# A change to a kernel

A Trainium2 kernel in raw Bass. Each change is traced through the code before it is run; then its result is given, and at the end why.

## The inputs

From the reference program:

~~~python
D_MODEL = 1024
BATCH = 1
SEQ = 512
DEPTH = 2
HEAD_DIM = 64
ATTN_HQ = 8
ATTN_HKV = 2
ATTN_GROUP = ATTN_HQ // ATTN_HKV
WINDOW = 128
ATTN_BLOCK = 128
ROT_DIM = HEAD_DIM // 4
ROPE_THETA = 500000.0
DN_H = 4
DN_DK = 64
DN_DV = 64
DN_CONV = 4
DN_CHUNK = 64
CV_GROUPS = 4
CV_C = CV_GROUPS * HEAD_DIM
CV_K = 31
ATTN_QW = ATTN_HQ * HEAD_DIM
ATTN_KVW = ATTN_HKV * HEAD_DIM
DN_KW = DN_H * DN_DK
DN_VW = DN_H * DN_DV
D_MIX = ATTN_QW + DN_VW + CV_C
IN_SIZES = (ATTN_QW, ATTN_KVW, ATTN_KVW, DN_KW, DN_KW, DN_VW, DN_H, DN_H, DN_VW, 2 * CV_C)
N_IN = ATTN_QW + 2 * ATTN_KVW + 2 * DN_KW + 2 * DN_VW + 2 * DN_H + 2 * CV_C
D_FF = 2816
N_EXPERTS = 8
TOP_K = 2
D_FF_EXPERT = 1024
N_DENSE = (DEPTH + 1) // 2
N_MOE = DEPTH // 2
EPS = 1e-6
kernel_name = 'hymba_style_swa_deltanet_conformer_moe_adaln'
~~~

The reference program's inputs, by name, type and shape:

~~~text
x: float32 [1, 512, 1024]
c: float32 [1, 1024]
positions: int32 [1, 512]
ada_w: float32 [2, 2, 1024, 3072]
ada_b: float32 [2, 2, 3072]
norm_mix_g: float32 [2, 1024]
norm_ffn_g: float32 [2, 1024]
w_in: float32 [2, 1024, 2312]
attn_sinks: float32 [2, 8]
dn_conv_w: float32 [2, 4, 768]
dn_a_log: float32 [2, 4]
dn_dt_bias: float32 [2, 4]
dn_norm_g: float32 [2, 64]
cv_dw_w: float32 [2, 31, 256]
cv_dw_b: float32 [2, 256]
cv_ln_g: float32 [2, 256]
cv_ln_b: float32 [2, 256]
w_out: float32 [2, 1024, 1024]
ffn_w_gate: float32 [1, 1024, 2816]
ffn_w_up: float32 [1, 1024, 2816]
ffn_w_down: float32 [1, 2816, 1024]
router_w: float32 [1, 1024, 8]
router_b: float32 [1, 8]
moe_w_gate: float32 [1, 8, 1024, 1024]
moe_w_up: float32 [1, 8, 1024, 1024]
moe_w_down: float32 [1, 8, 1024, 1024]
final_norm_g: float32 [1024]
~~~

## The kernel

This version passes the check below. Parts that the changes do not touch are left out, as marked.

~~~python
import numpy as np
import concourse.bass as bass
from concourse import mybir
from contextlib import ExitStack
F32 = mybir.dt.float32
F32R = mybir.dt.float32r
I32 = mybir.dt.int32
ALU = mybir.AluOpType
ACT = mybir.ActivationFunctionType
AX = mybir.AxisListType
P = 128
D = 1024
S = 512
DC = D // P
# ... lines 15 to 22 left out
D_FF = 2816
FC = D_FF // P
NE = 8
FE = 1024 // P
N_IN_TILES = 18
EPS = 1e-6
NEG = -1.0e30
Q0, K0, V0, DQ, DK, DV, DZ, CA, CB = 0, 4, 5, 6, 8, 10, 12, 14, 16
C_COLS = {}
_at = 0
# ... lines 33 to 39 stand in the diff
P_COLS = {}
_at = 0
for _n, _w in (("adab", 96), ("ng", 4 * DC), ("fg", DC), ("c", DC), ("wba", DEPTH * DC * 8), ("dtb", DEPTH),
# ... lines 43 to 47 left out
N_PAR = _at
T_IN = [0, 70 + 16]
T_OUT = [18, 70 + 16 + 18]
# ... lines 51 to 64 stand in the diff
        lo, hi = C_COLS[name]
        c[:a.shape[0], lo:hi] = a.reshape(a.shape[0], hi - lo)
    p = np.arange(P)
# ... lines 68 to 90 left out
    put("reset", np.tile((np.arange(S) % 64 != 0) * 1.0, (P, 1)))
# ... lines 92 to 100 left out
    put("invf", np.where(d < ROT, inv[d % (ROT // 2)], 0.0)[:, None])
    put("rotm", (d < ROT)[:, None] * 1.0)
    put("nrotm", (d >= ROT)[:, None] * 1.0)
# ... lines 104 to 111 stand in the diff
            return stack.enter_context(nc.sbuf_tensor(name, [P] + shape, dt))
        sems = {}
        def sem(name):
            if name not in sems:
                sems[name] = ctx.enter_context(nc.semaphore(name))
            return sems[name]
# ... lines 118 to 120 left out
        hhi = sb("hhi", [DC, S], F32R)
        hlo = sb("hlo", [DC, S], F32R)
# ... lines 123 to 125 left out
        mod = sb("mod", [96])
        sclg = sb("sclg", [4, DC])
        small = sb("small", [256])
        cosb = sb("cosb", [S])
        sinb = sb("sinb", [S])
        rstd = sb("rstd", [S])
        with ExitStack() as room:
            scr = sb("scr", [17 * 1024], stack=room)
            proj = sb("proj", [N_IN_TILES, S], stack=room)
# ... lines 135 to 140 left out
        with ExitStack() as room:
            ghi = sb("ghi", [FC, S], F32R, stack=room)
            glo = sb("glo", [FC, S], F32R, stack=room)
# ... lines 144 to 154 stand in the diff
            lo, hi = C_COLS[name]
            return cst[0:rows, lo:hi]
        def PR(name, n=0, w=1, rows=P):
# ... lines 158 to 188 left out
        ROTT = unit(6, 3)[:, 0:5 * S].rearrange("p (c s) -> p c s", c=5)
# ... lines 190 to 195 left out
        def _(sp):
            sp.dma_start(cst[:], consts).then_inc(sem("inputs_in"), 16)
            sp.dma_start(par[:], params).then_inc(sem("inputs_in"), 16)
            sp.dma_start(x[:], xT.rearrange("(c p) s -> p c s", p=P)).then_inc(sem("inputs_in"), 16)
            sp.dma_start(posi[:], pos.partition_broadcast(P)).then_inc(sem("inputs_in"), 16)
            def load_ada(i, j, first=False):
                if not first:
                    sp.wait_ge(sem("ada_acc"), 4 * i + j - 3)
# ... lines 204 to 207 left out
            for j in range(2):
                sp.dma_start(raw[:, j, 0:DC * P], w8[j, :, :]).then_inc(sem(f"tile_in{j}"), 16)
# ... lines 210 to 212 left out
            def load_tile(src, n, slot, g, width):
                sp.wait_ge(sem("lo_ready"), g - 1)
                sp.dma_start(raw[:, slot, 0:width], src[bass.ds(n, 1), :, :].rearrange("a p n -> p (a n)"))\
                    .then_inc(sem(f"tile_in{slot}"), 16)
            with sp.Fori(1, T_DN0 // 2) as i:
                for j in range(2):
                    load_tile(w8, 2 * i + j, j, 2 * i + j, DC * P)
# ... lines 220 to 228 stand in the diff
        @block.gpsimd
# ... lines 230 to 235 stand in the diff
            with pe.Fori(0, 12) as i:
                for j in range(4):
                    pe.wait_ge(sem("ada_acc"), 4 * i + j + 1)
# ... lines 239 to 243 left out
                pe.wait_ge(sem("sq_ready"), s + 1)
# ... lines 245 to 247 left out
            def tile(g, slot, b, rhs_hi, rhs_lo, k0, kn, start, stop):
                pe.wait_ge(sem("lo_ready"), g + 1)
                n = 0
                for k in range(kn):
                    w_hi = whi[:, slot, k * P:(k + 1) * P]
                    w_lo = wlo[:, slot, k * P:(k + 1) * P]
                    for a, r in ((w_hi, rhs_hi), (w_hi, rhs_lo), (w_lo, rhs_hi)):
                        ins = pe.matmul(ps[:, b, :], a, r[:, k0 + k, :], start=(start and n == 0),
                                        stop=(stop and n == 3 * kn - 1))
                        n += 1
                ins.then_inc(sem("tile_done"), 1)
            def pairs(iters, g0, u0, rhs_hi, rhs_lo, base=0, ubase=0, hidden=None):
                with pe.Fori(0, iters) as i:
                    for j in range(2):
                        if hidden is not None and j == 0:
                            pe.wait_ge(sem("glo_ready"), hidden)
                        pe.wait_ge(sem(f"bank_free{j}"), u0 + ubase + i)
                        tile(g0 + base + 2 * i + j, j, j, rhs_hi, rhs_lo, 0, DC, True, True)
            def h_ready(s):
                pe.wait_ge(sem("h_ready"), 8 * s + 8)
            for layer in range(DEPTH):
# ... lines 269 to 391 left out
                for n in range(2):
                    ins = pe.matmul(ps[:, 3, :], C("ones"), proj[:, CB + n, :], start=(n == 0), stop=(n == 1))
                ins.then_inc(sem("cvar_done"), 1)
# ... lines 395 to 402 stand in the diff
                        for j in range(2):
                            pe.wait_ge(sem(f"bank_free{j}"), U_DN0 + i)
                            for half in range(2):
# ... lines 406 to 427 stand in the diff
            count = {}
            def mark(ins, name, n=1):
                count[name] = count.get(name, 0) + n
                ins.then_inc(sem(name), 1)
                act.wait_ge(sem(name), count[name])
            def split(slot, g, use, width=DC * P):
                act.wait_ge(sem(f"tile_in{slot}"), use)
                if not (isinstance(g, int) and g < 2):
                    act.wait_ge(sem("tile_done"), g - 1)
                act.activation(whi[:, slot, 0:width], raw[:, slot, 0:width], ACT.Copy).then_inc(sem("hi_ready"), 1)
# ... lines 438 to 444 stand in the diff
                act.wait_ge(sem("ssum_ready"), s + 1)
                act.activation(rstd[:], ps[:, 2, :], ACT.Sqrt, scale=1.0 / D, bias=C("eps")).then_inc(sem("rms_ready"), 1)
                if s == 4:
                    return
                for k in range(DC):
# ... lines 450 to 456 stand in the diff
            act.activation(sinb[:], ang[:, 2, :], ACT.Sin).then_inc(sem("sincos"), 1)
            act.activation(cosb[:], ang[:, 3, :], ACT.Sin).then_inc(sem("sincos"), 1)
# ... lines 459 to 461 left out
            for layer in range(DEPTH):
                v = layer + 1
                norm(2 * layer)
                g0 = T_IN[layer]
                with act.Fori(0, 9) as i:
                    for j in range(2):
                        split(j, g0 + 2 * i + j + 2, 16 * i + 8 * g0 + 32)
                        act.wait_ge(sem("tile_done"), g0 + 2 * i + j + 1)
                        act.activation(proj[:, bass.ds(2 * i + j, 1), :], ps[:, j:j + 1, :], ACT.Copy)\
                            .then_inc(sem(f"bank_free{j}"), 1)
                for j in range(2):
                    act.wait_ge(sem(f"bank_free{j}"), U_IN[layer] + 9)
                for n in range(4):
# ... lines 475 to 485 left out
                    for a in range(2):
# ... lines 487 to 489 left out
                        act.activation(PT[:, :, lo // P:2, :],
                                       ps[:, 4:6, :].rearrange("p b (c k q) -> p (b c) k q", c=2, k=2)[:, :, lo // P:2, :],
                                       ACT.Copy).then_inc(sem("pt_ready"), 1)
# ... lines 493 to 500 left out
                act.activation(unit(11, 2)[:, 0:1024], ps[:, 2:4, :].rearrange("p b n -> p (b n)"), ACT.Sqrt,
                               scale=64.0, bias=C("eps64"))
                act.activation(unit(11, 2)[:, 1024:2048], ps[:, 4:6, :].rearrange("p b n -> p (b n)"), ACT.Sqrt,
                               bias=C("eps")).then_inc(sem("dn_norm_ready"), 1)
# ... lines 505 to 520 left out
                act.activation(UC, ps[:, 0:2, :].rearrange("p b n -> p (b n)"), ACT.Copy).then_inc(sem("uc_ready"), 1)
# ... lines 522 to 524 left out
                act.activation(unit(10), ps[:, 0:2, :].rearrange("p b n -> p (b n)"), ACT.Sqrt, scale=1.0 / 64,
                               bias=C("eps")).then_inc(sem("orms_ready"), 1)
                act.wait_ge(sem("cxc_ready"), v)
                act.activation(proj[:, CB:CB + 2, :], proj[:, 6:8, :], ACT.Square).then_inc(sem("csq_ready"), 1)
                act.wait_ge(sem("cvar_done"), v)
                act.activation(rstd[:], ps[:, 3, :], ACT.Sqrt, scale=1.0 / 256, bias=C("eps")).then_inc(sem("crms_ready"), 1)
                act.wait_ge(sem("cn_ready"), v)
                for n in range(2):
                    mark(act.activation(proj[:, 6 + n, :], proj[:, 6 + n, :], ACT.Silu,
                                        scale=PR("lng", layer * 2 + n), bias=PR("lnb", layer * 2 + n)), "cy_ready")
                act.wait_ge(sem("yd_ready"), v)
                act.activation(hhi[:], proj[:, 0:8, :], ACT.Copy).then_inc(sem("yhi_ready"), 1)
                g0 = T_OUT[layer]
# ... lines 538 to 541 left out
                def gate_up(g0, k0, u0, off=0, uoff=0):
                    def step(i, j, width):
                        split(j, g0 + off + 2 * i + j + 2, 16 * i + 8 * (g0 + off) + 32, width)
                    def one(i, width):
                        step(i, 0, width)
                        act.wait_ge(sem("tile_done"), g0 + off + 2 * i + 1)
# ... lines 548 to 557 stand in the diff
                    one = gate_up(T_GU0, 0, U_GU0)
                    with act.Fori(0, FC - 1) as i:
                        one(i, DC * P)
                    with act.Fori(FC - 1, FC) as i:
                        one(i, KD * P)
                    with act.Fori(0, 7) as i:
                        for j in range(2):
                            split(j, T_DN0 + 2 * i + j + 2, 16 * i + 8 * T_DN0 + 32, KD * P)
# ... lines 566 to 580 stand in the diff
            count = {}
            here = [0]
            def link(ins):
                here[0] += 1
                ins.then_inc(sem("dve_step"), 1)
                dve.wait_ge(sem("dve_step"), here[0])
            def mark(ins, name):
                count[name] = count.get(name, 0) + 1
                ins.then_inc(sem(name), 1)
                dve.wait_ge(sem(name), count[name])
            def tt(out, a, b, op=ALU.mult):
                return dve.tensor_tensor(out, a, b, op)
            def stt(out, a, s, b, op0=ALU.mult, op1=ALU.add):
                return dve.scalar_tensor_tensor(out=out, in0=a, scalar=s, in1=b, op0=op0, op1=op1)
            def split(slot, g, width=DC * P):
                dve.wait_ge(sem("hi_ready"), g + 1)
                dve.tensor_tensor(wlo[:, slot, 0:width], raw[:, slot, 0:width], whi[:, slot, 0:width].bitcast(F32),
                                  ALU.subtract).then_inc(sem("lo_ready"), 1)
            def norm(s):
                dve.wait_ge(sem("rms_ready"), s + 1)
                link(dve.reciprocal(rstd[:], rstd[:]))
                if s == 4:
                    for k in range(DC):
                        stt(h[:, k, :], x[:, k, :], PR("fg", k), rstd[:], ALU.mult, ALU.mult).then_inc(sem("out_ready"), 1)
# ... lines 605 to 610 stand in the diff
            dve.wait_ge(sem("inputs_in"), 64)
            two_pi = 2 * np.pi
            c1 = 6.28125
            c2 = float(np.float32(np.round((two_pi - c1) * 2 ** 17) / 2 ** 17))
# ... lines 615 to 660 left out
            for layer in range(DEPTH):
                v = layer + 1
                norm(2 * layer)
                g0 = T_IN[layer]
                with dve.Fori(0, 9) as i:
                    for j in range(2):
                        split(j, g0 + 2 * i + j + 2)
# ... lines 668 to 676 stand in the diff
                for n in range(4):
                    lo = P if n == 0 else 0
                    w = 256 - lo
# ... lines 680 to 698 left out
                for n in range(6):
                    o = unit(0, 3)[:, n * S:(n + 1) * S]
                    src = proj[:, DQ + n, :]
                    w = lambda k: PR("dconv", (layer * 6 + n) * 4 + k)
                    link(dve.tensor_scalar(o, src, w(3), None, ALU.mult))
                    for k in (2, 1, 0):
                        d = 3 - k
                        if (n, k) == (5, 0):
                            stt(o[:, d:], src[:, :S - d], w(k), o[:, d:]).then_inc(sem("dconv_done"), 1)
# ... lines 708 to 714 left out
                def taps(m):
                    for _ in range(min(m, len(tap_list))):
                        d, n = tap_list.pop(0)
                        o = proj[:, 6 + n, :]
                        src = proj[:, CA + n, :]
# ... lines 720 to 821 left out
                def residual(n, j, done, gate, uses):
                    dve.wait_ge(sem("tile_done"), done)
                    dve.wait_ge(sem(f"bank_free{j}"), uses)
                    stt(x[:, bass.ds(n, 1), :], ps[:, j:j + 1, :], mod[:, bass.ds(n + gate, 1)], x[:, bass.ds(n, 1), :])\
                        .then_inc(sem(f"bank_free{j}"), 1)
                g0 = T_OUT[layer]
                with dve.Fori(0, 4) as i:
                    for j in range(2):
                        split(j, g0 + 2 * i + j + 2)
                        residual(2 * i + j, j, g0 + 2 * i + j + 1, layer * 48 + 16, U_OUT[layer] + i)
# ... lines 832 to 849 stand in the diff
                if layer == 0:
                    with dve.Fori(0, FC - 1) as i:
# ... lines 852 to 863 left out
                    for j in range(2):
                        dve.wait_ge(sem(f"bank_free{j}"), X_USES[2])
                else:
                    def slot(n):
                        return logit[:, n * 32:(n + 1) * 32].rearrange("p (t e) -> p t e", t=4)
                    def four(n):
                        return small[:, 204 + 4 * n:208 + 4 * n]
                    def wide(ap):
                        return ap.unsqueeze(2).broadcast_to([P, 4, NE])
# ... lines 873 to 875 left out
                    for n, (src, hot) in enumerate(((0, 3), (4, 5))):
# ... lines 877 to 879 left out
                        link(dve.tensor_reduce(four(3), slot(1), AX.X, ALU.max))
                        link(tt(slot(hot), slot(1), wide(four(3)), ALU.is_equal))
# ... lines 882 to 911 stand in the diff
def _tiles(w):
    k, n = w.shape
    return w.reshape(k // P, P, n // P, P).transpose(2, 1, 0, 3).reshape(n // P, P, k)
def kernel(**inputs):
# ... lines 916 to 922 left out
    tiles = []
    for layer in range(DEPTH):
        tiles.append(_tiles(a["w_in"][layer][:, in_cols]))
        tiles.append(_tiles(a["w_out"][layer][out_rows]))
# ... lines 927 to 938 stand in the diff
    params = np.zeros((P, N_PAR), np.float32)
    def put(name, v):
        lo, hi = P_COLS[name]
        params[:v.shape[0], lo:hi] = v.reshape(v.shape[0], hi - lo)
# ... lines 943 to 952 left out
    put("dng", np.tile(a["dn_norm_g"].T, (2, 1)))
    put("cconv", a["cv_dw_w"].reshape(DEPTH, CV_K, 2, P).transpose(3, 0, 2, 1))
    for name, key in (("cb", "cv_dw_b"), ("lng", "cv_ln_g"), ("lnb", "cv_ln_b")):
        put(name, a[key].reshape(DEPTH, 2, P).transpose(2, 0, 1))
    put("rw", a["router_w"][0].reshape(DC, P, NE).transpose(1, 0, 2))
# ... lines 958 to 964 stand in the diff
    args = [nc.dram_tensor(f"in_{k}", v.shape, mybir.dt.from_np(v.dtype), kind="ExternalInput").ap()
            for k, v in arrays.items()]
# ... lines 967 to 970 left out
~~~

## The check

Each version is built for the chip and then run in the instruction-level simulator with its race detector on. The run must end, and the outputs must be finite and agree with the reference within bounds. A version can fail by a data race, a semaphore race, a deadlock, NaN or inf, wrong values, a read of memory that it has not written, or a refusal by the build. The simulator fills memory that was never written with NaN and refuses most reads of bytes that still belong to an earlier tile.

## Change 1, to the kernel above

~~~diff
--- before.py
+++ after.py
@@ -33,7 +33,7 @@
 for _n, _w in (("ident", 128), ("ones", 128), ("bones", 128), ("rot", 128), ("istk", 64), ("amask", 256),
                ("mincT", 64), ("bd", 128), ("lev", 6 * 128), ("lev1c", 64), ("reset", 512),
                ("selb", 256), ("selg", 256), ("invf", 1), ("rotm", 1), ("nrotm", 1),
-               ("eps", 1), ("eps64", 1), ("rank", 8)):
+               ("eps", 1), ("eps64", 1), ("rank", 8), ("before", 128), ("iota", 128), ("part", 1), ("blocks", 16 * 8)):
     C_COLS[_n] = (_at, _at + _w)
     _at += _w
 N_CONST = _at
@@ -51,14 +51,18 @@
 T_GU0 = 26
 T_DN0 = 70
 T_MOE = 70 + 16 + 26
-T_END = T_MOE + NE * 24
+NB = 2 * S // P + NE - 1
+NT = 24
+NUN = NT // 2
+UNITS = [("g", 0, 0), ("g", 0, 4), ("u", 0, 0), ("u", 0, 4), ("g", 1, 0), ("g", 1, 4), ("u", 1, 0), ("u", 1, 4),
+         ("d", 0, 0), ("d", 1, 0), ("d", 0, 4), ("d", 1, 4)]
 KD = FC // 2
 U_IN = [1, 1 + 9 + 4 + 22 + 4]
 U_OUT = [1 + 9, U_IN[1] + 9]
 U_GU0 = U_OUT[0] + 4
 U_DN0 = U_GU0 + 22
 U_MOE = U_OUT[1] + 4
-X_USES = [1, U_GU0, U_IN[1], U_MOE, U_MOE + NE * 12]
+X_USES = [1, U_GU0, U_IN[1], U_MOE]
 def constants():
     c = np.zeros((P, N_CONST), np.float32)
     def put(name, a):
@@ -104,8 +108,12 @@
     put("eps", np.full((P, 1), EPS))
     put("eps64", np.full((P, 1), 64 * EPS))
     put("rank", np.tile(8.0 - np.arange(8), (P, 1)))
+    put("before", (p[:, None] < p[None, :]) * 1.0)
+    put("iota", np.tile(p * 1.0, (P, 1)))
+    put("part", p[:, None] * 1.0)
+    put("blocks", np.tile(np.repeat(np.arange(16.0), 8), (P, 1)))
     return c
-def trunk(nc, xT, consts, params, pos, ada, w8, w11, outT):
+def trunk(nc, xT, consts, params, pos, ada, w8, w11, wm, outT):
     ctx = ExitStack()
     with ctx:
         def sb(name, shape, dt=F32, stack=ctx):
@@ -144,11 +152,28 @@
             sg = sb("sg", [S], stack=room)
             gt = sb("gt", [S], stack=room)
         with ExitStack() as room:
-            sb("experts_hidden", [FE, S], stack=room)
-            comb = sb("comb", [NE, S], stack=room)
-            combt = sb("combt", [S], stack=room)
-            combm = sb("combm", [S], stack=room)
-            logit = sb("logit", [4 * NE * 8], stack=room)
+            rawm = sb("rawm", [3, 4 * S], stack=room)
+            whm = sb("whm", [4, 2 * S], F32R, stack=room)
+            wlm = sb("wlm", [4, 2 * S], F32R, stack=room)
+            xgh = sb("xgh", [DC, P], F32R, stack=room)
+            xgl = sb("xgl", [DC, P], F32R, stack=room)
+            hih = sb("hih", [FE, P], F32R, stack=room)
+            hil = sb("hil", [FE, P], F32R, stack=room)
+            yh = sb("yh", [D], F32R, stack=room)
+            yl = sb("yl", [D], F32R, stack=room)
+            sgm = sb("sgm", [2, S], stack=room)
+            tm = sb("tm", [2, S], stack=room)
+            bc = sb("bc", [4, S], stack=room)
+            G = sb("G", [4, P], F32R, stack=room)
+            SC = sb("SC", [S], F32R, stack=room)
+            junk = sb("junk", [S], stack=room)
+            logit = sb("logit", [8 * 32], stack=room)
+            rt = sb("rt", [96], stack=room)
+            ebi = sb("ebi", [16], I32, stack=room)
+        def rawm_tile(t):
+            return rawm[:, t // 2 % 3, (t % 2) * 1024:(t % 2) * 1024 + 1024]
+        def lo_counts(t):
+            return (t + 1) - (t + 1) // 3, (t + 1) // 3
         h = scr[:, 0:DC * S].rearrange("p (c s) -> p c s", c=DC)
         ps = ctx.enter_context(nc.psum_tensor("ps", [P, 8, 512], F32))
         def C(name, rows=P):
@@ -220,9 +245,32 @@
             with sp.Fori(0, 8) as i:
                 for j in range(2):
                     load_tile(w11, 2 * i + j, j, 2 * i + j + T_DN0, KD * P)
-            with sp.Fori(0, (T_END + 2 - T_DN0 - 16) // 2) as i:
+            with sp.Fori(0, (T_MOE + 2 - T_DN0 - 16) // 2) as i:
                 for j in range(2):
                     load_tile(w8, 2 * i + j + T_DN0, j, 2 * i + j + T_DN0 + 16, DC * P)
+            sp.wait_ge(sem("htok_lo"), 4)
+            def load_unit(b, expert, u, first=False):
+                at = expert * NUN + u
+                if not isinstance(at, int):
+                    at = sp.snap(at, min_val=0, max_val=NE * NUN - 1)
+                if not first:
+                    back, t = (0, 2 * (u - 3) + 1) if u >= 3 else (1, 2 * (u + NUN - 3) + 1)
+                    nd, npool = lo_counts(t)
+                    split = 16 * (b - back) + nd
+                    sp.wait_ge(sem("lom_dve"), split)
+                    sp.wait_ge(sem("lom_pool"), split)
+                sp.dma_start(rawm[:, u % 3, :], wm[bass.ds(at, 1), :, :].rearrange("a p n -> p (a n)"))\
+                    .then_inc(sem(f"unit_in{u % 3}"), 16)
+            sp.wait_ge(sem("eb_ready"), 1)
+            first = sp.value_load(ebi[0:1, 0:1], min_val=0, max_val=NE - 1)
+            for u in range(NUN):
+                load_unit(0, first, u, u < 3)
+            with sp.Fori(1, NB) as b:
+                expert = sp.value_load(ebi[0:1, bass.ds(b, 1)], min_val=0, max_val=NE - 1)
+                for u in range(NUN):
+                    load_unit(b, expert, u)
+            for u in range(2):
+                load_unit(NB, 0, u)
             sp.wait_ge(sem("out_ready"), DC)
             sp.dma_start(outT.rearrange("(c p) s -> p c s", p=P), h).then_inc(sem("stored"), 16)
             sp.wait_ge(sem("stored"), 16)
@@ -230,6 +278,16 @@
         def _(pool):
             for name in ("bank_free0", "bank_free1", "glo_ready"):
                 pool.sem_inc(sem(name), 1)
+            pool.sem_inc(sem("tilem_done"), 4)
+            pool.sem_inc(sem("xm_done"), DC)
+            def low(b, t):
+                pool.wait_ge(sem("him_ready"), NT * b + t + 1)
+                pool.tensor_tensor(wlm[:, t % 4, :], rawm_tile(t), whm[:, t % 4, :].bitcast(F32), ALU.subtract)\
+                    .then_inc(sem("lom_pool"), 2)
+            with pool.Fori(0, NB) as b:
+                for t in range(2, NT, 3):
+                    low(b, t)
+            low(NB, 2)
         @block.tensor
         def _(pe):
             pe.wait_ge(sem("inputs_in"), 64)
@@ -395,8 +453,8 @@
                 pe.wait_ge(sem("ylo_ready"), v)
                 pairs(4, T_OUT[layer], U_OUT[layer], hhi, hlo)
                 squares(2 * layer + 1)
-                h_ready(2 * layer + 1)
                 if layer == 0:
+                    h_ready(1)
                     pairs(FC, T_GU0, U_GU0, hhi, hlo)
                     pe.wait_ge(sem("glo_ready"), 1 + FC)
                     with pe.Fori(0, 4) as i:
@@ -406,22 +464,96 @@
                                 tile(T_DN0 + 4 * i + 2 * j + half, half, j, ghi, glo, half * KD, KD,
                                      half == 0, half == 1)
                 else:
+                    pe.wait_ge(sem("hs_ready"), 4 * DC)
                     for t in range(4):
                         for k in range(DC):
                             ins = pe.matmul(ps[:, 3, t * NE:(t + 1) * NE], h[:, k, t * P:(t + 1) * P],
                                             PR("rw", k * NE, NE), start=(k == 0), stop=(k == DC - 1))
                     ins.then_inc(sem("logits_done"), 1)
-                    pe.wait_ge(sem("combine_ready"), 1)
-                    for t in range(4):
-                        ins = pe.transpose(ps[0:NE, 4, t * P:(t + 1) * P], logit[:, 64 + t * NE:64 + (t + 1) * NE], C("ident"))
-                    ins.then_inc(sem("combt_done"), 1)
-                    for e in range(NE):
-                        pe.wait_ge(sem("combm_ready"), e + 1)
-                        pe.matmul(ps[:, 5, :], C("ones", NE), combm[0:NE, :], start=True, stop=True)\
-                            .then_inc(sem("comb_done"), 1)
-                    with pe.Fori(0, NE) as e:
-                        pairs(FE, T_MOE, U_MOE, hhi, hlo, 24 * e, 12 * e)
-                        pairs(4, T_MOE + 16, U_MOE + 8, ghi, glo, 24 * e, 12 * e, 1 + FC + FE + FE * e)
+                    for c in range(4):
+                        if c >= 2:
+                            pe.wait_ge(sem("htok_lo"), c - 1)
+                        for k in range(DC):
+                            ins = pe.transpose(ps[:, 6 * (c % 2) + k // 4, (k % 4) * P:(k % 4) * P + P],
+                                               h[:, k, c * P:(c + 1) * P], C("ident"))
+                        ins.then_inc(sem("htok_done"), 1)
+                    pe.wait_ge(sem("sel_ready"), 1)
+                    sel = logit[:, 224:256]
+                    for c in range(4):
+                        for c2 in range(c + 1):
+                            pe.matmul(ps[:, 4, c * NE:(c + 1) * NE], C("before") if c2 == c else C("ones"),
+                                      sel[:, c2 * NE:(c2 + 1) * NE], start=(c2 == 0), stop=(c2 == c))
+                    for c in range(4):
+                        ins = pe.matmul(ps[:, 5, 0:NE], C("ones"), sel[:, c * NE:(c + 1) * NE], start=(c == 0), stop=(c == 3))
+                    ins.then_inc(sem("ranks_done"), 1)
+                    for q in range(4):
+                        pe.wait_ge(sem("diag_ready"), q + 1)
+                        if q:
+                            pe.wait_ge(sem("bc_ready"), q)
+                        pe.matmul(ps[:, 2, :], C("ones"), junk[:], start=True, stop=True).then_inc(sem("bc_done"), 1)
+                    def gather(b):
+                        pe.wait_ge(sem("G_ready"), 1 + b)
+                        for half, part in ((0, hhi), (2, hlo)):
+                            tok = part[:].rearrange("p c s -> p (c s)").rearrange("p (c d) -> p c d", c=4)
+                            for k in range(DC):
+                                for c in range(4):
+                                    ins = pe.matmul(ps[:, half + k // 4, (k % 4) * P:(k % 4) * P + P],
+                                                    tok[:, c, k * P:(k + 1) * P], G[:, c, :], start=(c == 0), stop=(c == 3))
+                            ins.then_inc(sem("gather_done"), 1)
+                    def scatter(chunks, b):
+                        for n in chunks:
+                            if n >= 4:
+                                pe.wait_ge(sem("xm_done"), DC * b + DC + n - 3)
+                            pe.matmul(ps[:, 4 + n % 4, :], yh[:, n * P:(n + 1) * P], SC[:], start=True, stop=False)
+                            pe.matmul(ps[:, 4 + n % 4, :], yl[:, n * P:(n + 1) * P], SC[:], start=False, stop=True)\
+                                .then_inc(sem("scatter_done"), 1)
+                    def turn(b, half):
+                        pe.wait_ge(sem("tm_ready"), 2 * b + half + 1)
+                        for q in range(4):
+                            ins = pe.transpose(ps[:, 4 + half, q * P:(q + 1) * P], tm[:, half, q * P:(q + 1) * P], C("ident"))
+                        ins.then_inc(sem("turn_done"), 1)
+                    pe.wait_ge(sem("htok_lo"), 4)
+                    gather(0)
+                    with pe.Fori(0, NB) as b:
+                        for t in range(NT):
+                            what, half, k0 = UNITS[t // 2]
+                            k0 += 2 * (t % 2)
+                            if t == 0:
+                                pe.wait_ge(sem("xgh_ready"), b + 1)
+                                pe.wait_ge(sem("xgl_ready"), b + 1)
+                            if t == 4:
+                                pe.wait_ge(sem("y_ready"), b + 1)
+                                pe.wait_ge(sem("SC_ready"), b + 1)
+                                scatter(range(0, 4), b)
+                            if t == 8:
+                                scatter(range(4, 8), b)
+                            if t == 12:
+                                pe.wait_ge(sem("xm_done"), DC * b + 2 * DC)
+                                turn(b, 0)
+                            if t == 16:
+                                pe.wait_ge(sem("hil_ready"), 2 * b + 1)
+                            if t == 20:
+                                turn(b, 1)
+                                gather(b + 1)
+                                pe.wait_ge(sem("hil_ready"), 2 * b + 2)
+                            nd, npool = lo_counts(t)
+                            if t % 3 == 2:
+                                pe.wait_ge(sem("lom_pool"), 16 * b + 2 * npool)
+                            else:
+                                pe.wait_ge(sem("lom_dve"), 16 * b + nd)
+                            bank = {"g": 2 * half, "u": 2 * half + 1, "d": 6 + half}[what]
+                            ah, al = (hih, hil) if what == "d" else (xgh, xgl)
+                            for q in range(2):
+                                k = k0 + q
+                                w_hi = whm[:, t % 4, q * S:(q + 1) * S]
+                                w_lo = wlm[:, t % 4, q * S:(q + 1) * S]
+                                pe.matmul(ps[:, bank, :], ah[:, k, :], w_hi, start=(k == 0), stop=False)
+                                pe.matmul(ps[:, bank, :], ah[:, k, :], w_lo, start=False, stop=False)
+                                ins = pe.matmul(ps[:, bank, :], al[:, k, :], w_hi, start=False, stop=(k == DC - 1))
+                            ins.then_inc(sem("tilem_done"), 1)
+                    pe.wait_ge(sem("y_ready"), NB + 1)
+                    pe.wait_ge(sem("SC_ready"), NB + 1)
+                    scatter(range(DC), NB)
             squares(4)
         @block.scalar
         def _(act):
@@ -438,7 +570,9 @@
             def use_of(g_half):
                 return 16 * g_half + 16
             def norm(s):
-                if s:
+                if s == 4:
+                    act.wait_ge(sem("xm_done"), DC * (NB + 2))
+                elif s:
                     for j in range(2):
                         act.wait_ge(sem(f"bank_free{j}"), X_USES[s])
                 act.activation(h, x[:], ACT.Square).then_inc(sem("sq_ready"), 1)
@@ -450,7 +584,8 @@
                     act.wait_ge(sem("hn_ready"), 8 * s + k + 1)
                     mark(act.activation(h[:, k, :], h[:, k, :], ACT.Identity, scale=sclg[:, s, k:k + 1],
                                         bias=mod[:, s * 24 + k:s * 24 + k + 1]), "hs_ready")
-                    act.activation(hhi[:, k, :], h[:, k, :], ACT.Copy).then_inc(sem("hhi_ready"), 1)
+                    if s < 3:
+                        act.activation(hhi[:, k, :], h[:, k, :], ACT.Copy).then_inc(sem("hhi_ready"), 1)
             act.wait_ge(sem("inputs_in"), 64)
             act.activation(cact[:, 0:DC], PR("c", 0, DC), ACT.Silu).then_inc(sem("cact_ready"), 1)
             act.wait_ge(sem("ang_ready"), 2)
@@ -548,10 +683,7 @@
                         act.wait_ge(sem("bank_free1"), u0 + uoff + i)
                         act.activation(sg[:], ps[:, 0, :], ACT.Silu).then_inc(sem("bank_free0"), 1)
                         step(i, 1, width)
-                        if layer == 0:
-                            act.wait_ge(sem("bank_free1"), u0 + uoff + i + 1)
-                        else:
-                            act.wait_ge(sem("gt_ready"), k0 - FC + i + 1)
+                        act.wait_ge(sem("bank_free1"), u0 + uoff + i + 1)
                         act.activation(ghi[:, bass.ds(i, 1), :], gt[:].unsqueeze(1), ACT.Copy).then_inc(sem("ghi_ready"), 1)
                     return one
                 if layer == 0:
@@ -566,15 +698,50 @@
                     for j in range(2):
                         split(j, T_DN0 + 16 + j, 16 * 7 + 8 * T_DN0 + 32)
                 else:
+                    for c in range(4):
+                        act.wait_ge(sem("htok_done"), c + 1)
+                        act.activation(hhi[:, 2 * c:2 * c + 2, :], ps[:, 6 * (c % 2):6 * (c % 2) + 2, :], ACT.Copy)\
+                            .then_inc(sem("htok_hi"), 1)
                     act.wait_ge(sem("route_in"), 1)
                     act.activation(small[:, 212:216], small[:, 212:216], ACT.Exp).then_inc(sem("route_exp"), 1)
-                    with act.Fori(0, NE) as e:
-                        one = gate_up(T_MOE, FC + FE * e, U_MOE, 24 * e, 12 * e)
-                        with act.Fori(0, FE) as i:
-                            one(i, DC * P)
-                        with act.Fori(0, 4) as i:
-                            for j in range(2):
-                                split(j, T_MOE + 16 + 24 * e + 2 * i + j + 2, 16 * i + 8 * (T_MOE + 16 + 24 * e) + 32)
+                    for q in range(4):
+                        act.wait_ge(sem("bc_done"), q + 1)
+                        act.activation(bc[:, q, :], ps[:, 2, :], ACT.Copy).then_inc(sem("bc_ready"), 1)
+                    def high(b, t):
+                        if t % 2 == 0:
+                            act.wait_ge(sem(f"unit_in{t // 2 % 3}"), 64 * b + 16 * (t // 6) + 16)
+                        act.wait_ge(sem("tilem_done"), NT * b + t + 1)
+                        act.activation(whm[:, t % 4, :], rawm_tile(t), ACT.Copy).then_inc(sem("him_ready"), 1)
+                    def tokens(b):
+                        act.wait_ge(sem("gather_done"), 2 * b + 1)
+                        act.activation(xgh[:], ps[:, 0:2, :].rearrange("p b (k s) -> p (b k) s", s=P), ACT.Copy)\
+                            .then_inc(sem("xgh_ready"), 1)
+                    def hidden(b, half):
+                        act.wait_ge(sem("turn_done"), 2 * b + half + 1)
+                        act.activation(hih[:, 4 * half:4 * half + 4, :],
+                                       ps[:, 4 + half, :].rearrange("p (k s) -> p k s", s=P), ACT.Copy)\
+                            .then_inc(sem("hih_ready"), 1)
+                    for t in range(4):
+                        high(0, t)
+                    tokens(0)
+                    with act.Fori(0, NB) as b:
+                        for t in range(NT):
+                            if t + 4 < NT:
+                                high(b, t + 4)
+                            else:
+                                high(b + 1, t + 4 - NT)
+                            if t in (3, 11):
+                                act.activation(sgm[:, t // 8, :], ps[:, 2 * (t // 8), :], ACT.Silu)\
+                                    .then_inc(sem("sgm_ready"), 1)
+                            if t == 11:
+                                hidden(b, 0)
+                            if t == 19:
+                                hidden(b, 1)
+                                tokens(b + 1)
+                            if t == 23:
+                                act.wait_ge(sem("pslot_ready"), b + 1)
+                                act.activation(yh[:], ps[:, 6:8, :].rearrange("p b n -> p (b n)"), ACT.Copy,
+                                               scale=rt[:, 80:81]).then_inc(sem("yh_ready"), 1)
             norm(4)
         @block.vector
         def _(dve):
@@ -605,6 +772,8 @@
                     return
                 for k in range(DC):
                     tt(h[:, k, :], x[:, k, :], rstd[:]).then_inc(sem("hn_ready"), 1)
+                if s == 3:
+                    return
                 for k in range(DC):
                     dve.wait_ge(sem("hhi_ready"), 8 * s + k + 1)
                     tt(hlo[:, k, :], h[:, k, :], hhi[:, k, :].bitcast(F32), ALU.subtract).then_inc(sem("h_ready"), 1)
@@ -668,9 +837,9 @@
                 dve.wait_ge(sem("ba_done"), v)
                 dve.tensor_copy(BA, ps[0:8, 3, :]).then_inc(sem("ba_copied"), 1)
                 dve.wait_ge(sem("rot_done"), v)
-                bc = lambda ap: ap.unsqueeze(1).broadcast_to([P, 5, S])
-                link(tt(ROTT, ps[:, 2:7, :], bc(sinb[:])))
-                link(tt(proj[:, 0:5, :], proj[:, 0:5, :], bc(cosb[:])))
+                five = lambda ap: ap.unsqueeze(1).broadcast_to([P, 5, S])
+                link(tt(ROTT, ps[:, 2:7, :], five(sinb[:])))
+                link(tt(proj[:, 0:5, :], proj[:, 0:5, :], five(cosb[:])))
                 tt(proj[:, 0:5, :], proj[:, 0:5, :], ROTT, ALU.add).then_inc(sem("rope_done"), 1)
                 dve.wait_ge(sem("vt_done"), v)
                 dve.tensor_copy(VTOK, ps[:, 7, :].rearrange("p (n d) -> p n d", n=4)).then_inc(sem("vtok_ready"), 1)
@@ -832,18 +1001,13 @@
                 for j in range(2):
                     dve.wait_ge(sem(f"bank_free{j}"), X_USES[2 * layer + 1])
                 norm(2 * layer + 1)
-                def gate_up(i, g0, k0, u0, width, e=None):
+                def gate_up(i, g0, k0, u0, width):
                     for j in range(2):
                         split(j, g0 + 2 * i + j + 2, width)
                     dve.wait_ge(sem("tile_done"), g0 + 2 * i + 2)
                     dve.wait_ge(sem("bank_free0"), u0 + i + 1)
                     dve.wait_ge(sem("glo_ready"), k0 + i + 1)
-                    if e is None:
-                        tt(gt[:].unsqueeze(1), ps[:, 1:2, :], sg[:].unsqueeze(1)).then_inc(sem("bank_free1"), 1)
-                    else:
-                        tt(gt[:].unsqueeze(1), ps[:, 1:2, :], sg[:].unsqueeze(1)).then_inc(sem("bank_free1"), 1)
-                        dve.wait_ge(sem("bank_free1"), u0 + i + 1)
-                        tt(gt[:].unsqueeze(1), gt[:].unsqueeze(1), comb[:, bass.ds(e, 1), :]).then_inc(sem("gt_ready"), 1)
+                    tt(gt[:].unsqueeze(1), ps[:, 1:2, :], sg[:].unsqueeze(1)).then_inc(sem("bank_free1"), 1)
                     dve.wait_ge(sem("ghi_ready"), k0 + i + 1)
                     tt(glo[:, bass.ds(i, 1), :], gt[:].unsqueeze(1), ghi[:, bass.ds(i, 1), :].bitcast(F32), ALU.subtract)\
                         .then_inc(sem("glo_ready"), 1)
@@ -882,30 +1046,129 @@
                         if n == 0:
                             link(stt(slot(4), slot(3), NEG, slot(0)))
                     mark(tt(four(2), four(1), four(0), ALU.subtract), "route_in")
+                    mark(tt(slot(7), slot(3), slot(5), ALU.add), "sel_ready")
+                    for c in range(4):
+                        dve.wait_ge(sem("htok_hi"), c + 1)
+                        tt(hlo[:, 2 * c:2 * c + 2, :], ps[:, 6 * (c % 2):6 * (c % 2) + 2, :],
+                           hhi[:, 2 * c:2 * c + 2, :].bitcast(F32), ALU.subtract).then_inc(sem("htok_lo"), 1)
+                    dve.wait_ge(sem("ranks_done"), 1)
+                    cnt, nblk, incl, base = (rt[:, 8 * q:8 * q + 8] for q in range(4))
+                    link(dve.tensor_copy(cnt, ps[:, 5, 0:NE]))
+                    link(dve.tensor_scalar(nblk, cnt, 0.0, None, ALU.is_gt))
+                    for q in range(1, 4):
+                        link(stt(nblk, cnt, float(q * P), nblk, ALU.is_gt, ALU.add))
+                    link(dve.tensor_tensor_scan(incl, C("ones")[:, 0:NE], nblk, 0.0, ALU.mult, ALU.add))
+                    link(tt(base, incl, nblk, ALU.subtract))
+                    link(dve.tensor_scalar(base, base, float(P), None, ALU.mult))
+                    link(tt(slot(6), ps[:, 4, 0:32].rearrange("p (t e) -> p t e", t=4),
+                            base.unsqueeze(1).broadcast_to([P, 4, NE]), ALU.add))
+                    for hot, q in ((3, 4), (5, 5)):
+                        link(tt(slot(1), slot(hot), slot(6)))
+                        link(dve.tensor_reduce(four(q), slot(1), AX.X, ALU.add))
+                    eb3 = junk[:, 0:128].rearrange("p (b e) -> p b e", b=16)
+                    link(tt(eb3, incl.unsqueeze(1).broadcast_to([P, 16, NE]),
+                            C("blocks").rearrange("p (b e) -> p b e", b=16), ALU.is_le))
+                    link(dve.tensor_reduce(rt[:, 40:56], eb3, AX.X, ALU.add))
+                    link(dve.tensor_scalar(rt[:, 40:56], rt[:, 40:56], float(NE - 1), None, ALU.min))
+                    mark(dve.tensor_copy(ebi[:], rt[:, 40:56]), "eb_ready")
                     dve.wait_ge(sem("route_exp"), 1)
                     link(dve.tensor_scalar(four(3), four(2), 1.0, None, ALU.add))
                     link(dve.reciprocal(four(3), four(3)))
                     link(tt(four(2), four(2), four(3)))
-                    link(tt(slot(3), slot(3), wide(four(3))))
-                    link(tt(slot(5), slot(5), wide(four(2))))
-                    mark(tt(slot(2), slot(3), slot(5), ALU.add), "combine_ready")
-                    dve.wait_ge(sem("combt_done"), 1)
-                    link(dve.tensor_copy(combt[0:NE, :], ps[0:NE, 4, :]))
-                    for e in range(NE):
-                        mark(dve.tensor_scalar(combm[0:NE, :], combt[0:NE, :], C("ident", NE)[:, e:e + 1], None, ALU.mult),
-                             "combm_ready")
-                        dve.wait_ge(sem("comb_done"), e + 1)
-                        link(dve.tensor_copy(comb[:, e, :], ps[:, 5, :]))
-                    with dve.Fori(0, NE) as e:
-                        with dve.Fori(0, FE) as i:
-                            gate_up(i, T_MOE + 24 * e, FC + FE * e, U_MOE + 12 * e, DC * P, e)
-                        with dve.Fori(0, 4) as i:
-                            for j in range(2):
-                                split(j, T_MOE + 16 + 24 * e + 2 * i + j + 2)
-                                residual(2 * i + j, j, T_MOE + 16 + 24 * e + 2 * i + j + 1, 72 + 16,
-                                         U_MOE + 8 + 12 * e + i)
-                    for j in range(2):
-                        dve.wait_ge(sem(f"bank_free{j}"), X_USES[4])
+                    diag = junk[:].rearrange("p (c j) -> p c j", c=4)
+                    ident3 = C("ident").unsqueeze(1).broadcast_to([P, 4, P])
+                    def along(ap4):
+                        return ap4.unsqueeze(2).broadcast_to([P, 4, P])
+                    for q, src in enumerate((4, 5, 3, 2)):
+                        if q:
+                            dve.wait_ge(sem("bc_done"), q)
+                        mark(tt(diag, ident3, along(four(src))), "diag_ready")
+                    dve.wait_ge(sem("bc_done"), 4)
+                    dve.wait_ge(sem("bc_ready"), 4)
+                    jcol, pslot = rt[:, 56:57], rt[:, 80:81]
+                    link(dve.tensor_copy(jcol, C("part")))
+                    dve.memset(yh[:].bitcast(I32), 0).then_inc(sem("zeroed"), 1)
+                    dve.memset(SC[:].bitcast(I32), 0).then_inc(sem("SC_ready"), 1)
+                    dve.memset(yl[:].bitcast(I32), 0).then_inc(sem("y_ready"), 1)
+                    iota3 = C("iota").unsqueeze(1).broadcast_to([P, 4, P])
+                    j4 = junk[:].rearrange("p (c j) -> p c j", c=4)
+                    PER = 9
+                    local = [0]
+                    def step(ins, b):
+                        local[0] += 1
+                        ins.then_inc(sem("block_step"), 1)
+                        dve.wait_ge(sem("block_step"), PER * b + local[0])
+                    def token_to_slot(link):
+                        link(tt(G[:], along(four(4)), iota3, ALU.is_equal))
+                        link(tt(j4, along(four(5)), iota3, ALU.is_equal))
+                        tt(G[:], G[:].bitcast(F32), j4, ALU.add).then_inc(sem("G_ready"), 1)
+                        link(dve.tensor_scalar(small[:, 220:228], small[:, 220:228], -float(P), None, ALU.add))
+                    def slot_to_token(link):
+                        link(stt(junk[:], bc[:, 0, :], jcol, bc[:, 2, :], ALU.is_equal, ALU.mult))
+                        link(dve.tensor_reduce(rt[:, 81:82], junk[:], AX.X, ALU.add))
+                        link(stt(junk[:], bc[:, 1, :], jcol, bc[:, 3, :], ALU.is_equal, ALU.mult))
+                        link(dve.tensor_reduce(rt[:, 82:83], junk[:], AX.X, ALU.add))
+                        tt(pslot, rt[:, 81:82], rt[:, 82:83], ALU.add).then_inc(sem("pslot_ready"), 1)
+                        link(dve.tensor_scalar(junk[:], bc[:, 0, :], jcol, None, ALU.is_equal))
+                        link(stt(SC[:], bc[:, 1, :], jcol, junk[:], ALU.is_equal, ALU.add))
+                        dve.tensor_scalar(jcol, jcol, float(P), None, ALU.add).then_inc(sem("SC_ready"), 1)
+                    def low(b, t):
+                        if t % 3 != 2:
+                            dve.wait_ge(sem("him_ready"), NT * b + t + 1)
+                            tt(wlm[:, t % 4, :], rawm_tile(t), whm[:, t % 4, :].bitcast(F32), ALU.subtract)\
+                                .then_inc(sem("lom_dve"), 1)
+                    def tokens(b):
+                        dve.wait_ge(sem("gather_done"), 2 * b + 2)
+                        dve.tensor_copy(xgl[:], ps[:, 2:4, :].rearrange("p b (k s) -> p (b k) s", s=P))\
+                            .then_inc(sem("xgl_ready"), 1)
+                    def add(n, b):
+                        dve.wait_ge(sem("scatter_done"), DC * b + n + 1)
+                        dve.wait_ge(sem("xm_done"), DC * b + n + 1)
+                        stt(x[:, n, :], ps[:, 4 + n % 4, :], mod[:, 88 + n:89 + n], x[:, n, :]).then_inc(sem("xm_done"), 1)
+                    def times(b, half):
+                        dve.wait_ge(sem("tilem_done"), NT * b + 8 * half + 12)
+                        dve.wait_ge(sem("sgm_ready"), 2 * b + half + 1)
+                        tt(tm[:, half, :], sgm[:, half, :], ps[:, 2 * half + 1, :]).then_inc(sem("tm_ready"), 1)
+                    def hidden(b, half):
+                        dve.wait_ge(sem("hih_ready"), 2 * b + half + 1)
+                        tt(hil[:, 4 * half:4 * half + 4, :], ps[:, 4 + half, :].rearrange("p (k s) -> p k s", s=P),
+                           hih[:, 4 * half:4 * half + 4, :].bitcast(F32), ALU.subtract).then_inc(sem("hil_ready"), 1)
+                    token_to_slot(link)
+                    for t in range(4):
+                        low(0, t)
+                    tokens(0)
+                    with dve.Fori(0, NB) as b:
+                        for t in range(NT):
+                            if t + 4 < NT:
+                                low(b, t + 4)
+                            else:
+                                low(b + 1, t + 4 - NT)
+                            if t == 3:
+                                for n in range(4):
+                                    add(n, b)
+                            if t == 7:
+                                times(b, 0)
+                                for n in range(4, DC):
+                                    add(n, b)
+                            if t == 9:
+                                slot_to_token(lambda ins: step(ins, b))
+                            if t == 11:
+                                hidden(b, 0)
+                            if t == 13:
+                                token_to_slot(lambda ins: step(ins, b))
+                            if t == 15:
+                                times(b, 1)
+                            if t == 19:
+                                hidden(b, 1)
+                                tokens(b + 1)
+                            if t == 23:
+                                dve.wait_ge(sem("yh_ready"), b + 1)
+                                stt(yl[:], ps[:, 6:8, :].rearrange("p b n -> p (b n)"), pslot, yh[:].bitcast(F32),
+                                    ALU.mult, ALU.subtract).then_inc(sem("y_ready"), 1)
+                    assert local[0] == PER, local
+                    for n in range(DC):
+                        add(n, NB)
+                    dve.wait_ge(sem("xm_done"), DC * (NB + 2))
             norm(4)
 def _chunks(a):
     return a.reshape((-1, P) + a.shape[1:]).swapaxes(0, 1)
@@ -927,12 +1190,11 @@
         if layer == 0:
             g, u = _tiles(a["ffn_w_gate"][0]), _tiles(a["ffn_w_up"][0])
             tiles.append(np.stack([g, u], 1).reshape(-1, P, D))
-    for e in range(NE):
-        g, u = _tiles(a["moe_w_gate"][0, e]), _tiles(a["moe_w_up"][0, e])
-        tiles.append(np.stack([g, u], 1).reshape(-1, P, D))
-        tiles.append(_tiles(a["moe_w_down"][0, e]))
     tiles.append(np.zeros((2, P, D), np.float32))
     w8 = np.concatenate(tiles)
+    which = {"g": a["moe_w_gate"][0], "u": a["moe_w_up"][0], "d": a["moe_w_down"][0]}
+    wm = np.stack([which[m][:, k * P:(k + 4) * P, f * S:(f + 1) * S].reshape(NE, 4, P, S).transpose(0, 2, 1, 3)
+                   for m, f, k in UNITS], 1).reshape(NE * NUN, P, 4 * S)
     wd = _tiles(a["ffn_w_down"][0]).reshape(DC, P, 2, KD * P)
     w11 = wd.transpose(0, 2, 1, 3).reshape(2 * DC, P, KD * P)
     ada = a["ada_w"].reshape(4, DC, P, 12, 256).transpose(0, 3, 2, 1, 4).reshape(48, P, DC * 256)
@@ -958,7 +1220,7 @@
     put("rb", np.broadcast_to(a["router_b"], (P, NE)))
     arrays = {
         "xT": a["x"][0].T, "consts": constants(), "params": params, "pos": a["positions"],
-        "ada": ada, "w8": w8, "w11": w11,
+        "ada": ada, "w8": w8, "w11": w11, "wm": wm,
     }
     nc = _bacc.Bacc("TRN2", target_bir_lowering=False, num_devices=1)
     arrays = {k: np.ascontiguousarray(v) for k, v in arrays.items()}
~~~

### Trace

1. The diff, in order.
 - Constants: "before", "iota", "part" and "blocks" are added. NB = 1024//128 + 7 = 15, NT = 24, NUN = 12. T_END and `X_USES[4]` go.
 - Buffers: the fourth room is refilled with rawm, whm, wlm, xgh/xgl, hih/hil, yh/yl, sgm, tm, bc, G, SC, junk, logit, rt and ebi.
 - SP: the w8 loop is shortened, `load_unit` is added, and expert numbers are read from ebi.
 - Pool: start credits for tilem_done (4) and xm_done (8); every third low part.
 - PE: token transposes, ranks, bc, gather, tiles, turn, scatter over banks 0-7.
 - ACT: hhi as token layout, high parts, Silu, hidden, yh. `norm(4)` waits on xm_done.
 - DVE: routing, slots, low parts, adds into x.
 - Host: wm replaces the expert tiles of w8.

2. Space. Room four: rawm 24576, whm and wlm 32768, xgh/xgl/hih/hil 16384, yh/yl 8192, sgm/tm 8192, bc 8192, G/SC/junk 6144, logit/rt/ebi 1472; 105920 bytes. Room one holds at least scr 69632 + proj 36864 = 106496. The room does not grow the peak, and the constants add 385 floats, 1540 bytes.

3. w8 tail. T_MOE = 112; the loop runs (114-86)/2 = 14 trips and loads tiles 86 to 113. The splits for layer 1's output run to g0+9 = 113. Counts agree.

4. Does rawm get refilled early? Unit u=3 in block 0 reuses slot 0: t = 1, nd = 2, so lom_dve >= 2 (tiles 0, 1) and lom_pool >= 2 (tile 2). Pool adds 2 for each of 8 tiles, 16 per block, and DVE adds 16. u=4: t = 3, nd = 3, lom_pool >= 3 needs tile 5, in unit 2, already loaded. Block 1, u=1: t = 21, nd = 15, pool needs eight tiles, up to 23, in unit 11, loaded. No cycle, and the reuse is covered. unit_in rises 64 per slot and block; tile t wants 64b + 16(t//6) + 16. Matches.

5. Tile ring of four. ACT waits `tilem_done >= 24b+t+1`; with the 4 credits, tile t-4 is finished. PE waits for the low part of each tile, so whm and wlm readers have gone. First, b=0 t=0: only the credit meets the wait, since PE cannot finish a tile before that high part. So credit and PE increments do not compete.

6. PSUM, block b. Silu at t=3 follows high(b,7), which needs tiles 0-3, bank 0; t=11 needs tiles 0-11, bank 2. `times` wants 24b+12 and 24b+20: tiles 0-7 and 0-15. Scatter 0-3 at t=4 follows y_ready, after yl's read of banks 6 and 7; scatter 4-7 waits for add n-4. `turn(b,0)` in bank 4 follows `xm_done >= 8b+16`, all eight adds. Down tiles in banks 6 and 7 come after that. `gather(b+1)` into banks 0-3 follows tm_ready 2b+2, so Silu and both products have read them. Tile 0 of the next block waits for xgh and xgl. ACT and DVE readers of one bank are chained by htok_hi, hih_ready and yh_ready. No conflict here.

7. Does anyone stall? ACT at t=11 issues high 15, then waits for turn, which PE reaches at t=12 after DVE's times at t=7 and adds. DVE's adds 4-7 at t=7 need PE t=8, whose lows (8-11) are already issued. ACT at t=19 waits for gather at PE t=20, with highs through 23 issued; G_ready comes from DVE t=13. block_step: slot_to_token links 6, token_to_slot 3, equal to PER = 9. No deadlock shows.

8. Values and first writes. Block 0 scatters zeros: yh, SC and yl are memset before SC_ready and y_ready reach 1. The positions four(4), four(5) and the weights four(3), four(2) arrive in bc as q = 0, 1, 2, 3; slot_to_token uses 0 with 2 and 1 with 3, consistently. jcol moves by 128 per block, as four(4) and four(5) move down by 128. ebi has 16 entries and 15 are read. Pool's operands are SBUF only, as the Trainium skill's PSUM page demands.

9. Aliasing of rooms. `rawm` opens the fourth room, `scr` the first, and each `with ExitStack() as room` releases its tensors at exit, so rawm starts where scr starts. `h = scr[:, 0:DC * S]` is floats 0-4095: exactly rawm slots 0 and 1. SP's added `sp.wait_ge(sem("htok_lo"), 4)` before the first unit treats it so: PE has then read h. The entry is ordered. Is the exit?

10. The exit. `norm(4)` has ACT write h with Square after `act.wait_ge(sem("xm_done"), DC * (NB + 2))` = 136 = 8 credits + 128 adds. The last loads are `load_unit(NB, 0, u)` for u = 0, 1, into slots 0 and 1. Their readers are ACT's highs of (15, 0..3), DVE's lows of 0, 1 and 3, and Pool's `low(NB, 2)`. ACT's highs lead through him_ready to DVE's low of 3, and its unit_in waits cover both DMAs. DVE's lows precede its final adds on the strict FIFO queue, and those adds feed xm_done.

11. Pool's read: `rawm_tile(2)` is slot 1, first half, floats 2048-3071, inside h. It runs after `him_ready >= 363` and raises lom_pool from 240 to 242. Who waits for 242? SP's largest wait is for (15, u=1): 16*14+15 = 239. PE's largest is b=14, t=23: 224+16 = 240. DVE and ACT never wait on lom_pool. The final scatter waits only for y_ready and SC_ready, both raised by DVE.

12. Can another chain order it? xm_done reaches 136 through DVE adds 0-7 of block 15, fed by scatter_done, fed by y_ready 16, fed by yh_ready 15. ACT issues yh after high(15,3), which waits `tilem_done >= 364`: tiles through (14,23). None depends on Pool's tile (15,2). In the loop PE's tile wait carried this order, but tile (15,2) has no matmul. So ACT's Square write, and later DVE's writes of h, are unordered with Pool's read. In time the read would usually finish first, but no semaphore says so.

13. Weighing. Ring, banks, counts and routing close on printed lines. What remains is a write after read at the tail: Pool's `low(NB, 2)` on rawm against `act.activation(h, x[:], ACT.Square)`. Values would probably come out right, so a detector that follows semaphore order is what should report it. The forecast is a data race; a pass remains possible if the detector judges by simulated time.

Verdict before the run: it fails with a data race (chance of passing: 32 in 100).

### Result

The version failed with a data race.

~~~text
RaceCondition: Single-core race (core 0)
WRITE(scr) without proper synchronization with prior op READ(rawm) which is Pool instruction #140, but this WRITE is only synchronized with Pool instructions through #139.
Prior Instruction I-517 :  PL TensorTensor out=[dt.float32r@wlm_set+2048:[[4096, 128], [1, 1024]]] in=[dt.float32@rawm_set+2048:[[6144, 128], [1, 1024]], dt.float32@whm_set+2048:[[4096, 128], [1, 1024]]] op=AluOpType.subtract  update:S[lom_pool]+=2
Current Instruction I-3590 : ACT Activation wait:S[xm_done]>=136 out=[dt.float32@scr_set:[[17408, 128], [1, 4096]]] in=[dt.float32@x_set:[[4096, 128], [1, 4096]], 0, 1, 0] func=ActivationFunctionType.Square  update:S[sq_ready]++1
~~~

## Trying a fix

Step 11 found it: Pool #140 is `low(NB, 2)`, reading `rawm` floats 2048-3071 and raising `lom_pool` to 242, while the ACT Square into `h` (`scr`) waits only for `xm_done` >= 136. ACT must also wait for that last count; later writers of `h` follow ACT.

~~~diff
--- before.py
+++ after.py
@@ -573,4 +573,5 @@
                 if s == 4:
                     act.wait_ge(sem("xm_done"), DC * (NB + 2))
+                    act.wait_ge(sem("lom_pool"), 16 * NB + 2)
                 elif s:
                     for j in range(2):
~~~

The count 16 * 15 + 2 = 242 is Pool's total, reached only by the flagged read, so the Square and DVE's later writes of `h` come after it. Pool needs `him_ready` 363, which ACT raises before `norm(4)`, so no cycle arises. No later increment can disturb the wait, and no space is added. A pass is likely; wrong values, hidden because the run stopped before the output comparison, remain the main risk. Chance of passing: 87 in 100.

The patched version passed the check.

The run confirms that one wait closes the reported race, that the check finds no second fault behind it, and that the outputs agree; the patched version was not run on a chip. The patch cures the fault with a real edge from Pool to ACT. It gives up only the overlap of Pool's last subtraction with ACT's Square. DVE's unused lows need no wait, since its final adds follow them.

## Why change 1 failed

A semaphore orders only the work that leads up to the count waited for; an increment beyond every wait orders nothing. Before the change `sb("experts_hidden", [FE, S], stack=room)` filled the first 4096 floats of the fourth room and its result was bound to no name, so no named tile of that room shared bytes with `h`. The experts' hidden values lay on those bytes in `ghi` of the third room, but every read of them led up to the residual adds for which `norm(4)` then waited. The change put `rawm` in that place.

On a chip the engines are equally unordered, but by the code a late read only spoils `wlm[:, 2, :]` for a tile that no matmul uses, outside `h`. The outputs would not change, so only the checker objects; not run.

The trace in hindsight. The forecast before the run was right. Steps 9 to 12 decided it. One clause of step 11 is false: the final scatter does not wait only for `y_ready` and `SC_ready`, since from n = 4 on it also waits for `xm_done`. DVE's adds raise that count to the values waited for, so the step's conclusion stands. The failing run settles the doubt left in step 13 about a detector that judges by simulated time: it reported the missing order. The patched version passed without a wait on `lom_dve`, which bears out step 10's ordering of DVE's lows through its final adds. Step 13's view that the values would probably come out right without the wait was not run.

To carry over. When a pipelined loop gains tail prefetches with no consumer, list every access to that tail, by the loads and by each engine, and find what orders each before the buffer's bytes are reused, such as a chain of waits. The consumer's wait that carried the order inside the loop is absent for the unused tiles.
